# A change to a kernel

A Trainium2 kernel in Tile. Each change is traced through the code before it is run; then its result is given, and at the end why.

## The inputs

From the reference program:

~~~python
D_MODEL = 2048
BATCH = 1
SEQ = 256
DEPTH = 1
CTX_LEN = 256
GRID_W = 64
N_MIXERS = 3
MIXER_NA = 0
MIXER_GMLP = 1
MIXER_CONV = 2
NA_HEADS = 16
HEAD_DIM = D_MODEL // NA_HEADS
WIN_H = 8
WIN_W = 16
QROWS = 2
GM_WIDTH = 2 * D_MODEL
GM_GROUPS = 16
GM_GROUP_DIM = GM_WIDTH // GM_GROUPS
GM_CHUNK = 128
FFN_DIM = 5504
N_MOD = 6
EPS = 1e-6
kernel_name = 'hybrid_na_gmlp_shortconv_dit_block'
_drawn_inputs = setup_inputs
def setup_inputs(seed: int = 0) -> dict:
    key = jax.random.key(seed)
    keys = iter(jax.random.split(key, 40))
    def nrm(shape, s):
        return jax.random.normal(next(keys), shape, jnp.float32) * s
    d = D_MODEL
    n_na = len(range(MIXER_NA, DEPTH, N_MIXERS))
    n_gm = len(range(MIXER_GMLP, DEPTH, N_MIXERS))
    n_sc = len(range(MIXER_CONV, DEPTH, N_MIXERS))
    return {
        'x': nrm((BATCH, SEQ, d), 1.0),
        'c': nrm((BATCH, d), 1.0),
        'ctx': nrm((BATCH, CTX_LEN, d), 1.0),
        'c_ctx': nrm((d,), 1.0),
        'norm_mix_g': 1.0 + nrm((DEPTH, d), 0.1),
        'norm_ffn_g': 1.0 + nrm((DEPTH, d), 0.1),
        'w_ada': nrm((DEPTH, d, N_MOD * d), 0.5 * d ** -0.5),
        'b_ada': nrm((DEPTH, N_MOD * d), 0.02),
        'na_w_qkv': nrm((n_na, d, 3 * d), d ** -0.5),
        'na_q_g': 1.0 + nrm((n_na, HEAD_DIM), 0.1),
        'na_k_g': 1.0 + nrm((n_na, HEAD_DIM), 0.1),
        'na_rpb': nrm((n_na, NA_HEADS, 2 * WIN_H - 1, 2 * WIN_W - 1), 0.2),
        'na_w_o': nrm((n_na, d, d), d ** -0.5),
        'gm_w_in': nrm((n_gm, d, 2 * GM_WIDTH), d ** -0.5),
        'gm_v_g': 1.0 + nrm((n_gm, GM_WIDTH), 0.1),
        'gm_w_s': nrm((n_gm, GM_GROUPS, GM_CHUNK, GM_CHUNK), GM_CHUNK ** -0.5),
        'gm_b_s': 1.0 + nrm((n_gm, GM_GROUPS, GM_CHUNK), 0.1),
        'gm_w_out': nrm((n_gm, GM_WIDTH, d), GM_WIDTH ** -0.5),
        'sc_w_in': nrm((n_sc, d, 3 * d), d ** -0.5),
        'sc_conv_w': nrm((n_sc, 3, d), 3 ** -0.5),
        'sc_w_out': nrm((n_sc, d, d), d ** -0.5),
        'ffn_w_up': nrm((DEPTH, d, 2 * FFN_DIM), d ** -0.5),
        'ffn_conv_w': nrm((DEPTH, 3, 2 * FFN_DIM), 3 ** -0.5),
        'ffn_conv_b': nrm((DEPTH, 2 * FFN_DIM), 0.02),
        'ffn_w_down': nrm((DEPTH, FFN_DIM, d), FFN_DIM ** -0.5),
    }
def setup_inputs(seed=0):
    import zlib
    import numpy as np
    out = dict(_drawn_inputs(seed))
    spreads = {}
    factors = {'norm_mix_g': 8.0,
     'b_ada': 3.006,
     'na_q_g': 8.0,
     'na_k_g': 8.0,
     'na_rpb': 8.0,
     'ffn_conv_b': 24.931,
     'norm_ffn_g': 4.387}
    for name, (base, spread) in spreads.items():
        noise = np.random.default_rng([zlib.crc32(name.encode()), seed]).standard_normal(out[name].shape)
        drawn = base * np.exp(spread * noise) if base else spread * noise
        out[name] = __import__('jax').numpy.asarray(drawn.astype(out[name].dtype))
    for name, factor in factors.items():
        out[name] = (out[name] * factor).astype(out[name].dtype)
    return out
~~~

## The kernel

This version passes the check below. Lines that stand in the diff are not repeated here, as marked.

~~~python
# ... lines 1 to 3 stand in the diff
from concourse import mybir
from concourse._compat import with_exitstack
from concourse.masks import make_identity
F32 = mybir.dt.float32
F32R = mybir.dt.float32r
AF = mybir.ActivationFunctionType
ALU = mybir.AluOpType
AX = mybir.AxisListType
P = 128
D = 2048
T = 256
KD = D // P
NH = 16
HD = 128
GRID = 64
WIN = 16
# ... lines 20 to 26 stand in the diff
S_CW = 162
S_CB = S_CW + 3 * 2 * KF
S_END = S_CB + 2 * KF
@with_exitstack
def block_kernel(
    ctx: ExitStack,
    tc: tile.TileContext,
    xT: bass.AP,
    ctxT: bass.AP,
    small: bass.AP,
    rpb: bass.AP,
    w_ada: bass.AP,
    w_qkv: bass.AP,
    w_o: bass.AP,
    w_up: bass.AP,
    w_down: bass.AP,
    out: bass.AP,
):
    nc = tc.nc
    cp = ctx.enter_context(tc.tile_pool(name="cp", bufs=1))
    wp = ctx.enter_context(tc.tile_pool(name="wp", bufs=1))
    big = ctx.enter_context(tc.tile_pool(name="big", bufs=1))
    ps = ctx.enter_context(tc.tile_pool(name="ps", bufs=1, space=bass.MemoryType.PSUM))
    dp = ctx.enter_context(tc.tile_pool(name="dp", bufs=1, space=bass.MemoryType.DRAM))
    def pj():
        return ps.tile([P, CH], F32, tag="pj", name="pj", bufs=6)
    def ms():
        return ps.tile([P, CH], F32, tag="ms", name="ms", bufs=2)
    sm = cp.tile([P, S_END], F32, name="sm")
    nc.sync.dma_start(sm, small)
    ident = cp.tile([P, P], F32, name="ident")
    make_identity(nc, ident)
    ones = cp.tile([P, P], F32, name="ones")
    nc.gpsimd.memset(ones, 1.0)
    mhalf = cp.tile([P, 4], F32, name="mhalf")
    nc.gpsimd.memset(mhalf, -0.5)
    sel = cp.tile([P, 2], F32, name="sel")
    nc.vector.tensor_copy(sel, ident[:, 0:2])
    for g in range(1, 4):
        nc.vector.tensor_add(sel, sel, ident[:, 32 * g : 32 * g + 2])
    maskt = cp.tile([P, GRID], F32, name="maskt")
    nc.gpsimd.memset(maskt, 0.0)
    for half in range(2):
        rows = slice(GRID * half, GRID * half + GRID)
        lo = maskt[rows, 0 : GRID - WIN]
        nc.gpsimd.affine_select(
            out=lo, in_=lo, pattern=[[1, GRID - WIN]], compare_op=ALU.is_ge, fill=NEG,
            base=WIN // 2, channel_multiplier=-1,
        )
        hi = maskt[rows, WIN:GRID]
        nc.gpsimd.affine_select(
# ... lines 78 to 87 stand in the diff
    kg = sm[:, S_KG : S_KG + 1]
    shT = cp.tile([P, KD, 2], F32, name="shT")
    gsT = cp.tile([P, KD, 2], F32, name="gsT")
    g1T = cp.tile([P, KD], F32, name="g1T")
    sh2T = cp.tile([P, KD], F32, name="sh2T")
    gs2T = cp.tile([P, KD], F32, name="gs2T")
# ... lines 94 to 115 stand in the diff
        r = pool.tile([P, 4], F32, tag=name + "r", name=name + "r", bufs=2)
        t = pool.tile([P, 4], F32, tag=name + "t", name=name + "t", bufs=2)
        nc.gpsimd.tensor_tensor(out=r[:, :n], in0=v, in1=mhalf[:, :n], op=ALU.pow)
        nc.vector.tensor_mul(t[:, :n], r[:, :n], r[:, :n])
        nc.vector.tensor_mul(t[:, :n], t[:, :n], v)
        nc.vector.tensor_scalar(
            out=t[:, :n], in0=t[:, :n], scalar1=-0.5, scalar2=1.5, op0=ALU.mult, op1=ALU.add
# ... lines 123 to 135 stand in the diff
        )
        r = rsqrt_newton(pool, v[:, :nb], nb, name)
# ... lines 138 to 333 stand in the diff
                nc.tensor.matmul(sp, qh[:, h4, tq], kl[:, h4, :], start=False, stop=False)
# ... lines 335 to 448 stand in the diff
        )
        nc.vector.scalar_tensor_tensor(
            out=y[:, 1:], in0=z[:, : T - 1], scalar=sm[:, cw : cw + 1], in1=y[:, 1:],
            op0=ALU.mult, op1=ALU.add,
        )
        nc.vector.scalar_tensor_tensor(
            out=y[:, : T - 1], in0=z[:, 1:], scalar=sm[:, cw + 2 : cw + 3], in1=y[:, : T - 1],
# ... lines 456 to 491 stand in the diff
    import concourse.tile as _tile
    from concourse import mybir as _mybir
    from concourse.bass_utils import run_bass_kernel_spmd as _run
    a = {k: _np.asarray(v) for k, v in inputs.items()}
    def cols(v):
        return _np.asarray(v).reshape(-1, P).T
    c2 = _np.stack([cols(a["c"][0]), cols(a["c_ctx"])], axis=2).reshape(P, 2 * KD)
    cw = _np.stack([cols(a["ffn_conv_w"][0, i]) for i in range(3)], axis=2).reshape(P, -1)
    small = _np.concatenate(
        [
            c2, cols(a["norm_mix_g"][0]), cols(a["norm_ffn_g"][0]), cols(a["b_ada"][0]),
            cols(a["na_q_g"][0]), cols(a["na_k_g"][0]), cw, cols(a["ffn_conv_b"][0]),
        ],
        axis=1,
# ... lines 506 to 512 stand in the diff
    nc = _bacc.Bacc("TRN2", target_bir_lowering=False, num_devices=1)
    args = [
        nc.dram_tensor(k, v.shape, _mybir.dt.from_np(v.dtype), kind="ExternalInput").ap()
# ... lines 516 to 522 stand in the diff
~~~

## The check

Each version is built for the chip and then run in the instruction-level simulator with its race detector on. The run must end, and the outputs must be finite and agree with the reference within bounds. A version can fail by a data race, a semaphore race, a deadlock, NaN or inf, wrong values, a read of memory that it has not written, or a refusal by the build. The simulator fills memory that was never written with NaN and refuses most reads of bytes that still belong to an earlier tile. Tile gives a tile its slot at its first write; tiles of one tag take their slots in the order in which the code first writes them, while other ready work may be reordered; a deadlock over slots is found when the kernel is built. The race detector takes semaphore waits and drains, with what follows from them, as order. Queue order serves between TensorE's matmuls and transposes, except in the row-tile case below; on another engine it does not order a compute instruction's write after an earlier compute instruction's read, whatever the distance. It also counts as data races, when nothing orders them, two engines on one PSUM bank and 32-partition quadrant, reads included; two matmuls from different row tiles of one tiling mode into one bank and quadrant; and two Pool instructions in which different Q7 cores both read or both write the same 16 partitions, the cores being counted from each operand's start partition. A wait on an engine's compute instruction covers its earlier compute instructions. Most reads of SBUF or PSUM bytes last written under another tensor's name are refused, padding included.

## Change 1, to the kernel above

~~~diff
--- before.py
+++ after.py
@@ -1,3 +1,4 @@
+from collections import deque
 from contextlib import ExitStack
 import concourse.bass as bass
 import concourse.tile as tile
@@ -20,7 +21,8 @@
 FF = 5504
 KF = FF // P
 CH = 512
-KT = 4
+KT = 2
+WA = 3
 EPS = 1e-6
 NEG = -1e30
 S_C, S_GM, S_GF, S_B, S_QG, S_KG = 0, 32, 48, 64, 160, 161
@@ -78,10 +80,9 @@
             out=hi, in_=hi, pattern=[[-1, GRID - WIN]], compare_op=ALU.is_ge, fill=NEG,
             base=WIN // 2 - 1 - WIN, channel_multiplier=1,
         )
-    s32 = cp.tile([P, KD, 32], F32, name="s32")
-    nc.vector.memset(s32, 0.0)
+    sT = cp.tile([P, KD, 2], F32, name="sT")
     nc.scalar.activation(
-        s32[:, :, 0:2], sm[:, S_C : S_C + 32].rearrange("p (k two) -> p k two", two=2), AF.Silu
+        sT, sm[:, S_C : S_C + 32].rearrange("p (k two) -> p k two", two=2), AF.Silu
     )
     qg = cp.tile([P, 1], F32, name="qg")
     nc.vector.tensor_scalar_mul(qg, sm[:, S_QG : S_QG + 1], HD ** -0.5)
@@ -94,22 +95,25 @@
     g2T = cp.tile([P, KD], F32, name="g2T")
     NDR, REP = 7, 66
     rp = cp.tile([NH * NDR, 31], F32, name="rp")
-    for h in range(NH):
-        nc.sync.dma_start(rp[NDR * h : NDR * h + NDR, :], rpb[h, 4 : 4 + NDR, :])
-    def wload(src, k0, kn, c0, cn):
-        w = wp.tile([P, KT, CH], F32, tag="wr", name="wr", bufs=4)
-        nc.sync.dma_start(
+    nc.scalar.dma_start(rp, rpb)
+    def wload(src, k0, kn, c0, cn, pool=None):
+        if pool:
+            w, eng = pool.tile([P, KT, CH], F32, tag="wa", name="wa", bufs=WA), nc.sync
+        else:
+            w, eng = wp.tile([P, KT, CH], F32, tag="wr", name="wr", bufs=5), nc.sync
+        eng.dma_start(
             w[:, :kn, :cn],
             src[k0 * P : (k0 + kn) * P, c0 : c0 + cn].rearrange("(k p) f -> p k f", p=P),
         )
         return w
-    def wsplit(w, k0, kn, cn):
-        hi = wp.tile([P, 2, CH], F32R, tag="wh", name="wh", bufs=2)
-        lo = wp.tile([P, 2, CH], F32R, tag="wl", name="wl", bufs=2)
-        nc.scalar.copy(hi[:, :kn, :cn], w[:, k0 : k0 + kn, :cn])
+    def wpair(src, k0, kn, c0, cn):
+        w = wload(src, k0, kn, c0, cn)
+        hi = wp.tile([P, KT, CH], F32R, tag="wh", name="wh", bufs=2)
+        lo = wp.tile([P, KT, CH], F32R, tag="wl", name="wl", bufs=2)
+        nc.scalar.copy(hi[:, :kn, :cn], w[:, :kn, :cn])
         nc.vector.tensor_tensor(
-            out=lo[:, :kn, :cn], in0=w[:, k0 : k0 + kn, :cn],
-            in1=hi[:, :kn, :cn].bitcast(F32), op=ALU.subtract,
+            out=lo[:, :kn, :cn], in0=w[:, :kn, :cn], in1=hi[:, :kn, :cn].bitcast(F32),
+            op=ALU.subtract,
         )
         return hi, lo
     def rsqrt_newton(pool, v, n, name):
@@ -123,13 +127,7 @@
         )
         nc.vector.tensor_mul(r[:, :n], r[:, :n], t[:, :n])
         return r[:, :n]
-    def rstd_rows(pool, acc, nb, name):
-        sp = ms()
-        for b in range(nb):
-            nc.tensor.matmul(
-                sp[:, b : b + 1], acc[:, b * P : (b + 1) * P], ones[:, 0:1], start=(b == 0),
-                stop=(b == nb - 1), skip_group_check=True,
-            )
+    def rstd_rows(pool, sp, nb, name):
         v = pool.tile([P, 4], F32, tag=name + "v", name=name + "v")
         nc.vector.tensor_scalar(
             out=v[:, :nb], in0=sp[:, :nb], scalar1=1.0 / D, scalar2=EPS, op0=ALU.mult, op1=ALU.add
@@ -138,196 +136,292 @@
         dg = pool.tile([P, 4, P], F32, tag=name + "d", name=name + "d")
         for b in range(nb):
             nc.vector.tensor_scalar_mul(dg[:, b, :], ident, r[:, b : b + 1])
-        bp = ms()
+        bp = pj()
         nc.tensor.matmul(
             bp[:, : nb * P], ones, dg[:, :nb, :].rearrange("p b t -> p (b t)"), start=True, stop=True
         )
         rb = pool.tile([P, nb * P], F32, tag=name + "b", name=name + "b")
         nc.vector.tensor_copy(rb, bp[:, : nb * P])
         return rb
-    def ada_cols(pool, i, c, dst, bias_only, gcol=None):
-        acc = pool.tile([P, CH], F32, tag="acc", name="acc", bufs=2)
-        for q in range(KD // KT):
-            w = wload(w_ada, q * KT, KT, i * D + c * CH, CH)
-            for k in range(KT):
-                kt = q * KT + k
-                s = s32[:, kt, 0:1]
-                if kt == 0:
-                    nc.vector.tensor_scalar_mul(acc, w[:, k, :], s)
-                else:
-                    nc.vector.scalar_tensor_tensor(
-                        out=acc, in0=w[:, k, :], scalar=s, in1=acc, op0=ALU.mult, op1=ALU.add
-                    )
-        sp = ms()
-        for b in range(4):
-            nc.tensor.matmul(
-                sp[:, b : b + 1], acc[:, b * P : (b + 1) * P], ones[:, 0:1], start=(b == 0),
-                stop=(b == 3), skip_group_check=True,
-            )
-        d = dst[:, 4 * c : 4 * c + 4]
-        nc.vector.tensor_add(d, sp[:, 0:4], sm[:, S_B + i * KD + 4 * c : S_B + i * KD + 4 * c + 4])
-        if not bias_only:
-            nc.vector.scalar_tensor_tensor(
-                out=d, in0=d, scalar=1.0, in1=sm[:, gcol + 4 * c : gcol + 4 * c + 4],
-                op0=ALU.add, op1=ALU.mult,
-            )
-    oT = big.tile([P, NH, T], F32, tag="row", name="oT")
-    hctx = ExitStack()
-    hp = hctx.enter_context(tc.tile_pool(name="hp", bufs=1))
-    hh = hp.tile([P, KD, 2 * T], F32R, name="hh")
-    hl = hp.tile([P, KD, 2 * T], F32R, name="hl")
-    xctx = ExitStack()
-    xp = xctx.enter_context(tc.tile_pool(name="xp", bufs=1))
-    xa = xp.tile([P, KD, 2 * T], F32, name="xa")
-    nc.sync.dma_start(xa[:, :, 0:T], xT.rearrange("(k p) t -> p k t", p=P))
-    nc.sync.dma_start(xa[:, :, T : 2 * T], ctxT.rearrange("(k p) t -> p k t", p=P))
-    rpx = xp.tile([NH * NDR, REP, 31], F32, name="rpx")
-    nc.gpsimd.tensor_copy(rpx, rp.unsqueeze(1).to_broadcast([NH * NDR, REP, 31]))
-    rpd = dp.tile([NH * NDR, REP * 31], F32, name="rpd")
-    nc.scalar.dma_start(rpd, rpx.rearrange("p a b -> p (a b)"))
-    sacc = xp.tile([P, 2 * T], F32, name="sacc")
-    for kt in range(KD):
-        if kt == 0:
-            nc.scalar.activation(sacc, xa[:, kt, :], AF.Square)
-        else:
-            sq = xp.tile([P, 2 * T], F32, tag="sq", name="sq", bufs=2)
-            nc.scalar.activation(sq, xa[:, kt, :], AF.Square)
-            nc.vector.tensor_add(sacc, sacc, sq)
-    rb = rstd_rows(xp, sacc, 4, "x")
-    for kt in range(KD):
-        nc.vector.tensor_mul(xa[:, kt, :], xa[:, kt, :], rb)
-    kps = [pj() for _ in range(4)]
-    qps = [pj() for _ in range(2)]
-    def nat_quarter(psl, q, c0):
-        w = wload(w_qkv, q * KT, KT, c0, CH)
-        for half in range(2):
-            wh, wl = wsplit(w, half * 2, 2, CH)
-            for tt, pt in enumerate(psl):
-                ts = slice(tt * P, (tt + 1) * P)
-                for k in range(2):
-                    kt = q * KT + half * 2 + k
-                    first, last = kt == 0, kt == KD - 1
-                    nc.tensor.matmul(pt, hh[:, kt, ts], wh[:, k, :], start=first, stop=False)
-                    nc.tensor.matmul(pt, hh[:, kt, ts], wl[:, k, :], start=False, stop=False)
-                    nc.tensor.matmul(pt, hl[:, kt, ts], wh[:, k, :], start=False, stop=last)
-    for j in range(KD // KT):
-        blk = slice(4 * j, 4 * j + 4)
-        for which in range(2):
-            ap_ = ms()
-            for q in range(KD // KT):
-                w = wload(w_ada, q * KT, KT, which * D + j * CH, CH)
+    class Pieces(deque):
+        credit = 0.0
+        def tick(self, rate):
+            self.credit += rate
+            while self.credit >= 1.0:
+                self.credit -= 1.0
+                if self:
+                    self.popleft()()
+        def drain(self):
+            while self:
+                self.popleft()()
+    def ahead(pieces, n):
+        pieces = list(pieces)
+        def piece(i):
+            if i == 0:
+                for load, _ in pieces[:n]:
+                    load()
+            if i + n < len(pieces):
+                pieces[i + n][0]()
+            pieces[i][1]()
+        return [lambda i=i: piece(i) for i in range(len(pieces))]
+    ada, side = Pieces(), Pieces()
+    def ada_tasks(pool, i, c, dst, gcol=None):
+        st = {}
+        def load(q):
+            st[q] = wload(w_ada, q * KT, KT, i * D + c * CH, CH, pool)
+        def part(q):
+            def run():
+                if q == 0:
+                    st["acc"] = pool.tile([P, CH], F32, tag="acc", name="acc", bufs=1)
+                acc = st["acc"]
+                w = st[q]
                 for k in range(KT):
-                    nc.tensor.matmul(
-                        ap_[32 * k : 32 * k + 32, :], s32[:, q * KT + k, :], w[:, k, :],
-                        start=(q == 0), stop=(q == KD // KT - 1), tile_position=(0, 32 * k),
-                    )
-            ev = xp.tile([P, CH], F32, tag="ev", name="ev", bufs=2)
-            nc.scalar.copy(ev, ap_)
+                    s = sT[:, q * KT + k, 0:1]
+                    first = q == 0 and k == 0
+                    dst = acc if first else w[:, k, :]
+                    if k == 0:
+                        nc.vector.tensor_scalar_mul(dst, w[:, k, :], s)
+                    else:
+                        nc.scalar.mul(dst, w[:, k, :], s)
+                    if not first:
+                        nc.gpsimd.tensor_add(acc, acc, w[:, k, :])
+                if q == KD // KT - 1:
+                    finish()
+            return run
+        def finish():
             sp = ms()
             for b in range(4):
                 nc.tensor.matmul(
-                    sp[:, 2 * b : 2 * b + 2], ev[:, b * P : (b + 1) * P], sel, start=(b == 0),
-                    stop=(b == 3), skip_group_check=True,
-                )
-            dst = (shT, gsT)[which][:, blk, :]
-            bcol = S_B + which * KD + 4 * j
+                    sp[:, b : b + 1], st["acc"][:, b * P : (b + 1) * P], ones[:, 0:1],
+                    start=(b == 0), stop=(b == 3), skip_group_check=True,
+                )
+            d = dst[:, 4 * c : 4 * c + 4]
+            bc = S_B + i * KD + 4 * c
+            nc.vector.tensor_add(d, sp[:, 0:4], sm[:, bc : bc + 4])
+            if gcol is not None:
+                nc.vector.scalar_tensor_tensor(
+                    out=d, in0=d, scalar=1.0, in1=sm[:, gcol + 4 * c : gcol + 4 * c + 4],
+                    op0=ALU.add, op1=ALU.mult,
+                )
+        return [(lambda q=q: load(q), part(q)) for q in range(KD // KT)]
+    hp = ctx.enter_context(tc.tile_pool(name="hp", bufs=1))
+    hh = hp.tile([P, KD, 2 * T], F32R, tag="hh", name="hh")
+    hl = hp.tile([P, KD, 2 * T], F32R, tag="hl", name="hl")
+    kctx = ExitStack()
+    kv = kctx.enter_context(tc.tile_pool(name="kv", bufs=1))
+    xctx = ExitStack()
+    xp = xctx.enter_context(tc.tile_pool(name="xp", bufs=1))
+    s32 = xp.tile([P, KD, 32], F32, name="s32")
+    nc.vector.memset(s32, 0.0)
+    nc.scalar.copy(s32[:, :, 0:2], sT)
+    xx = big.tile([P, KD, 2 * T], F32, tag="row", name="xx")
+    xl, xc = xx[:, :, :T], xx[:, :, T:]
+    for part in range(4):
+        ks = slice(part * KD // 4, (part + 1) * KD // 4)
+        nc.sync.dma_start(xl[:, ks, :], xT.rearrange("(k p) t -> p k t", p=P)[:, ks, :])
+        nc.sync.dma_start(xc[:, ks, :], ctxT.rearrange("(k p) t -> p k t", p=P)[:, ks, :])
+    rpx = xp.tile([P, 4 * CH], F32, tag="wx", name="rpx", bufs=3)
+    rpv = rpx[: NH * NDR, : REP * 31]
+    nc.gpsimd.tensor_copy(
+        rpv.rearrange("p (a b) -> p a b", b=31), rp.unsqueeze(1).to_broadcast([NH * NDR, REP, 31])
+    )
+    rpd = dp.tile([NH * NDR, REP * 31], F32, name="rpd")
+    nc.scalar.dma_start(rpd, rpv)
+    sacc = None
+    for kt in range(KD):
+        sq = xp.tile([P, 2 * T], F32, tag="sq", name="sq", bufs=2)
+        nc.scalar.activation(sq, xx[:, kt, :], AF.Square)
+        if sacc is None:
+            sacc = sq
+        else:
+            nacc = xp.tile([P, 2 * T], F32, tag="sacc", name="sacc", bufs=2)
+            nc.vector.tensor_add(nacc, sacc, sq)
+            sacc = nacc
+    sums = pj()
+    for b in range(4):
+        nc.tensor.matmul(
+            sums[:, b : b + 1], sacc[:, b * P : (b + 1) * P], ones[:, 0:1],
+            start=(b == 0), stop=(b == 3), skip_group_check=True,
+        )
+    rb = rstd_rows(xp, sums, 4, "x")
+    def nat(psl, tt0, w, kt0, first, last):
+        wh, wl = w
+        for i, pt in enumerate(psl):
+            ts = slice((tt0 + i) * P, (tt0 + i + 1) * P)
+            for k in range(2):
+                kt = kt0 + k
+                a, z = first and k == 0, last and k == 1
+                nc.tensor.matmul(pt, hh[:, kt, ts], wh[:, k, :], start=a, stop=False)
+                nc.tensor.matmul(pt, hh[:, kt, ts], wl[:, k, :], start=False, stop=False)
+                nc.tensor.matmul(pt, hl[:, kt, ts], wh[:, k, :], start=False, stop=z)
+            side.tick(0.75)
+    def project(c0, nt):
+        psl = [pj() for _ in range(nt)]
+        for kt in range(0, KD, KT):
+            nat(psl, 0, wpair(w_qkv, kt, KT, c0, CH), kt, kt == 0, kt == KD - KT)
+            ada.tick(0.425 * nt)
+        return psl
+    kps = [pj() for _ in range(4)]
+    GR = 256
+    NB = GR // P
+    def ada_step(j, work=()):
+        ap_ = ms()
+        for q in range(4):
+            if q < len(work):
+                work[q]()
+            w = xp.tile([P, 4, 2, GR], F32, tag="wx", name="wx", bufs=3)
+            for which in range(2):
+                c0 = which * D + j * GR
+                nc.sync.dma_start(
+                    w[:, :, which, :],
+                    w_ada[q * CH : (q + 1) * CH, c0 : c0 + GR].rearrange("(k p) f -> p k f", p=P),
+                )
+            for k in range(4):
+                nc.tensor.matmul(
+                    ap_[32 * k : 32 * k + 32, :], s32[:, 4 * q + k, :],
+                    w[:, k, :, :].rearrange("p a b -> p (a b)"),
+                    start=(q == 0), stop=(q == 3), tile_position=(0, 32 * k),
+                )
+        for piece in work[4:]:
+            piece()
+        ev = xp.tile([P, CH], F32, tag="ev", name="ev")
+        nc.scalar.copy(ev, ap_)
+        sp = ms()
+        for b in range(2 * NB):
+            nc.tensor.matmul(
+                sp[:, 2 * b : 2 * b + 2], ev[:, b * P : (b + 1) * P], sel, start=(b == 0),
+                stop=(b == 2 * NB - 1), skip_group_check=True,
+            )
+        blk = slice(NB * j, NB * j + NB)
+        for which, dst in ((0, shT), (1, gsT)):
+            bcol = S_B + which * KD + NB * j
             nc.vector.tensor_tensor(
-                out=dst, in0=sp[:, 0:8].rearrange("p (b two) -> p b two", two=2),
-                in1=sm[:, bcol : bcol + 4].unsqueeze(2).to_broadcast([P, 4, 2]), op=ALU.add,
+                out=dst[:, blk, :],
+                in0=sp[:, 2 * NB * which : 2 * NB * (which + 1)].rearrange("p (b two) -> p b two", two=2),
+                in1=sm[:, bcol : bcol + NB].unsqueeze(2).to_broadcast([P, NB, 2]), op=ALU.add,
             )
-            if which == 1:
+        nc.vector.scalar_tensor_tensor(
+            out=gsT[:, blk, :], in0=gsT[:, blk, :], scalar=1.0,
+            in1=sm[:, S_GM + NB * j : S_GM + NB * j + NB].unsqueeze(2).to_broadcast([P, NB, 2]),
+            op0=ALU.add, op1=ALU.mult,
+        )
+        for kt in range(NB * j, NB * j + NB):
+            for st, x_ in ((0, xl), (1, xc)):
+                t = slice(st * T, (st + 1) * T)
                 nc.vector.scalar_tensor_tensor(
-                    out=dst, in0=dst, scalar=1.0,
-                    in1=sm[:, S_GM + 4 * j : S_GM + 4 * j + 4].unsqueeze(2).to_broadcast([P, 4, 2]),
-                    op0=ALU.add, op1=ALU.mult,
-                )
-        for kt in range(4 * j, 4 * j + 4):
-            for st in range(2):
-                t = slice(st * T, (st + 1) * T)
-                nc.scalar.activation(
-                    xa[:, kt, t], xa[:, kt, t], AF.Identity,
-                    bias=shT[:, kt, st : st + 1], scale=gsT[:, kt, st : st + 1],
-                )
-            nc.vector.tensor_copy(hh[:, kt, :], xa[:, kt, :])
-            nc.vector.tensor_tensor(
-                out=hl[:, kt, :], in0=xa[:, kt, :], in1=hh[:, kt, :].bitcast(F32), op=ALU.subtract
-            )
-        nat_quarter(kps, j, D)
-        nat_quarter(qps, j, 0)
+                    out=x_[:, kt, :], in0=x_[:, kt, :], scalar=gsT[:, kt, st : st + 1], in1=rb[:, t],
+                    op0=ALU.mult, op1=ALU.mult,
+                )
+                sh = shT[:, kt, st : st + 1]
+                nc.scalar.activation(hh[:, kt, t], x_[:, kt, :], AF.Identity, bias=sh)
+                nc.vector.scalar_tensor_tensor(
+                    out=hl[:, kt, t], in0=x_[:, kt, :], scalar=sh, in1=hh[:, kt, t].bitcast(F32),
+                    op0=ALU.add, op1=ALU.subtract,
+                )
+    vsum = kv.tile([P, 4, CH], F32, tag="kh", name="vsum")
+    qsum = kv.tile([P, 4, CH], F32, tag="kl", name="qsum")
+    def first_products(j):
+        kt0 = NB * j
+        st = {}
+        def k_pair(h0):
+            if h0 == 0:
+                st["k"] = wpair(w_qkv, kt0, NB, D, CH)
+            nat(kps[h0 : h0 + 2], h0, st["k"], kt0, j == 0, kt0 == KD - NB)
+        def acc_pair(c0, acc, h0):
+            if h0 == 0:
+                st[c0] = wpair(w_qkv, kt0, NB, c0, CH)
+            pr_ = [pj() for _ in range(2)]
+            nat(pr_, h0, st[c0], kt0, True, True)
+            for i in range(2):
+                if j == 0:
+                    nc.scalar.copy(acc[:, h0 + i, :], pr_[i])
+                else:
+                    nc.vector.tensor_add(acc[:, h0 + i, :], acc[:, h0 + i, :], pr_[i])
+        return [
+            lambda: k_pair(0), lambda: k_pair(2), lambda: acc_pair(2 * D, vsum, 0),
+            lambda: acc_pair(2 * D, vsum, 2), lambda: acc_pair(0, qsum, 0),
+        ]
+    ada_step(0)
+    for j in range(KD // NB):
+        work = first_products(j)
+        if j + 1 < KD // NB:
+            ada_step(j + 1, work)
+        else:
+            for piece in work:
+                piece()
     xctx.close()
+    om = big.tile([P, NH, 2 * T], F32R, tag="row", name="om")
     actx = ExitStack()
     ap = actx.enter_context(tc.tile_pool(name="ap", bufs=1))
+    def row2k(name):
+        return ap.tile([P, CH], F32, tag="r2", name=name, bufs=3)
     def norm_transpose(pt, gcol, dh, dl, t0):
-        sq = ap.tile([P, CH], F32, tag="sq", name="sq")
-        nc.scalar.activation(sq, pt, AF.Square)
         ss = ap.tile([P, 4], F32, tag="ss", name="ss", bufs=2)
-        nc.vector.tensor_reduce(
-            out=ss, in_=sq.rearrange("p (h d) -> p h d", d=HD), axis=AX.X, op=ALU.add
-        )
+        qn = row2k("qn")
+        for h in range(4):
+            hc = slice(h * HD, (h + 1) * HD)
+            nc.scalar.activation(qn[:, hc], pt[:, hc], AF.Square, accum_out=ss[:, h : h + 1])
         nc.vector.tensor_scalar(
             out=ss, in0=ss, scalar1=1.0 / HD, scalar2=EPS, op0=ALU.mult, op1=ALU.add
         )
         r = rsqrt_newton(ap, ss, 4, "n")
-        qn = ap.tile([P, 4, HD], F32, tag="qn", name="qn", bufs=2)
         nc.vector.tensor_tensor(
-            out=qn, in0=pt.rearrange("p (h d) -> p h d", d=HD),
+            out=qn.rearrange("p (h d) -> p h d", d=HD), in0=pt.rearrange("p (h d) -> p h d", d=HD),
             in1=r.unsqueeze(2).to_broadcast([P, 4, HD]), op=ALU.mult,
         )
         tp = ms()
         for h in range(4):
-            nc.tensor.transpose(tp[:, h * P : (h + 1) * P], qn[:, h, :], ident)
+            nc.tensor.transpose(tp[:, h * P : (h + 1) * P], qn[:, h * HD : (h + 1) * HD], ident)
         tpv = tp.rearrange("p (h t) -> p h t", t=P)
         nc.scalar.activation(dh[:, :, t0 : t0 + P], tpv, AF.Copy, scale=gcol)
         nc.vector.scalar_tensor_tensor(
             out=dl[:, :, t0 : t0 + P], in0=tpv, scalar=gcol,
             in1=dh[:, :, t0 : t0 + P].bitcast(F32), op0=ALU.mult, op1=ALU.subtract,
         )
-    for g in range(4):
-        if g:
-            kps = [pj() for _ in range(4)]
-            for q in range(KD // KT):
-                nat_quarter(kps, q, D + g * CH)
-        kh = ap.tile([P, 4, 2 * T], F32R, tag="kh", name="kh")
-        kl = ap.tile([P, 4, 2 * T], F32R, tag="kl", name="kl")
+    def split_k(kps):
+        kh = kv.tile([P, 4, 2 * T], F32R, tag="kh", name="kh")
+        kl = kv.tile([P, 4, 2 * T], F32R, tag="kl", name="kl")
         for tt in range(4):
             norm_transpose(kps[tt], kg, kh, kl, tt * P)
-        if g:
-            qps = [pj() for _ in range(2)]
-            for q in range(KD // KT):
-                nat_quarter(qps, q, g * CH)
+        return kh, kl
+    def split_q(qps):
         qh = ap.tile([P, 4, T], F32R, tag="qh", name="qh")
         ql = ap.tile([P, 4, T], F32R, tag="ql", name="ql")
         for tt in range(2):
             norm_transpose(qps[tt], qg, qh, ql, tt * P)
+        return qh, ql
+    def split_v(vps):
         vh = ap.tile([P, 4, CH], F32R, tag="vh", name="vh")
         vl = ap.tile([P, 4, CH], F32R, tag="vl", name="vl")
-        def project_v():
-            vps = [pj() for _ in range(4)]
-            for q in range(KD // KT):
-                nat_quarter(vps, q, 2 * D + g * CH)
-            for tt in range(4):
-                nc.scalar.copy(vh[:, tt, :], vps[tt])
-                nc.vector.tensor_tensor(
-                    out=vl[:, tt, :], in0=vps[tt], in1=vh[:, tt, :].bitcast(F32), op=ALU.subtract
-                )
-        for h4 in range(4):
+        for tt in range(4):
+            nc.scalar.copy(vh[:, tt, :], vps[tt])
+            nc.vector.tensor_tensor(
+                out=vl[:, tt, :], in0=vps[tt], in1=vh[:, tt, :].bitcast(F32), op=ALU.subtract
+            )
+        return vh, vl
+    def attention(g, q, k, v):
+        (qh, ql), (kh, kl), (vh, vl) = q, k, v
+        def head(h4):
             h = 4 * g + h4
-            bt = ap.tile([P, 6, GRID], F32, tag="bt", name="bt", bufs=2)
-            for half in range(2):
-                nc.sync.dma_start(
-                    bt[GRID * half : GRID * half + GRID],
-                    bass.AP(
-                        rpd.tensor,
-                        rpd.offset + (h * NDR + 1 - half) * REP * 31 + 15,
-                        [[30, GRID], [REP * 31, 6], [1, GRID]],
-                    ),
-                )
-            nc.gpsimd.tensor_tensor(
-                out=bt, in0=bt, in1=maskt.unsqueeze(1).to_broadcast([P, 6, GRID]), op=ALU.add
-            )
-            pth = ap.tile([P, 4, T], F32R, tag="pth", name="pth")
-            ptl = ap.tile([P, 4, T], F32R, tag="ptl", name="ptl")
-            for qt in range(2):
+            st = {}
+            def scores(qt):
+                if qt == 0:
+                    st["bt"] = ap.tile([P, 6, GRID], F32, tag="bt", name="bt", bufs=2)
+                    for half in range(2):
+                        nc.gpsimd.dma_start(
+                            st["bt"][GRID * half : GRID * half + GRID],
+                            bass.AP(
+                                rpd.tensor,
+                                rpd.offset + (h * NDR + 1 - half) * REP * 31 + 15,
+                                [[30, GRID], [REP * 31, 6], [1, GRID]],
+                            ),
+                        )
+                    nc.gpsimd.tensor_tensor(
+                        out=st["bt"], in0=st["bt"],
+                        in1=maskt.unsqueeze(1).to_broadcast([P, 6, GRID]), op=ALU.add,
+                    )
+                    st["ph"] = ap.tile([P, 4, T], F32R, tag="pth", name="pth")
+                    st["pl"] = ap.tile([P, 4, T], F32R, tag="ptl", name="ptl")
                 tq = slice(qt * P, (qt + 1) * P)
                 sp = ms()
                 nc.tensor.matmul(sp, qh[:, h4, tq], kh[:, h4, :], start=True, stop=False)
@@ -335,114 +429,156 @@
                 nc.tensor.matmul(sp, ql[:, h4, tq], kh[:, h4, :], start=False, stop=True)
                 s0 = 2 - 2 * qt
                 nc.vector.tensor_add(
-                    sp[:, :T], sp[:, :T], bt[:, s0 : s0 + 4, :].rearrange("p a b -> p (a b)")
+                    sp[:, :T], sp[:, :T],
+                    st["bt"][:, s0 : s0 + 4, :].rearrange("p a b -> p (a b)"),
                 )
                 nm = ap.tile([P, 1], F32, tag="nm", name="nm", bufs=2)
                 nc.vector.tensor_reduce(out=nm, in_=sp, axis=AX.X, op=ALU.max, negate=True)
-                pr = ap.tile([P, 2 * T], F32, tag="pr", name="pr", bufs=2)
+                pr = row2k("pr")
                 rs = ap.tile([P, 1], F32, tag="rs", name="rs", bufs=2)
                 nc.scalar.activation(pr, sp, AF.Exp, bias=nm, accum_out=rs)
                 nc.vector.reciprocal(rs, rs)
-                nc.vector.tensor_scalar_mul(pr, pr, rs)
-                tp = ms()
+                nc.scalar.mul(pr, pr, rs)
+                st[qt] = pr
+            def turn(qt):
+                tq = slice(qt * P, (qt + 1) * P)
+                pr, tp = st[qt], ms()
                 for kt in range(4):
                     nc.tensor.transpose(
                         tp[:, kt * P : (kt + 1) * P], pr[:, kt * P : (kt + 1) * P], ident
                     )
                 tpv = tp.rearrange("p (k q) -> p k q", q=P)
-                nc.scalar.copy(pth[:, :, tq], tpv)
+                nc.scalar.copy(st["ph"][:, :, tq], tpv)
                 nc.vector.tensor_tensor(
-                    out=ptl[:, :, tq], in0=tpv, in1=pth[:, :, tq].bitcast(F32), op=ALU.subtract
-                )
-            if h4 == 0:
-                project_v()
-            op = ms()
-            hc = slice(h4 * HD, (h4 + 1) * HD)
-            for kt in range(4):
-                nc.tensor.matmul(op[:, :T], vh[:, kt, hc], pth[:, kt, :], start=(kt == 0), stop=False)
-                nc.tensor.matmul(op[:, :T], vh[:, kt, hc], ptl[:, kt, :], start=False, stop=False)
-                nc.tensor.matmul(op[:, :T], vl[:, kt, hc], pth[:, kt, :], start=False, stop=(kt == 3))
-            nc.scalar.copy(oT[:, h, :], op[:, :T])
-        for c in range(4):
-            if g < 3:
-                (
-                    lambda: ada_cols(ap, 2, c, g1T, True),
-                    lambda: ada_cols(ap, 3, c, sh2T, True),
-                    lambda: ada_cols(ap, 4, c, gs2T, False, S_GF),
-                )[g]()
-    actx.close()
-    hctx.close()
-    def proj(src, kn, c0, cn, mov):
+                    out=st["pl"][:, :, tq], in0=tpv, in1=st["ph"][:, :, tq].bitcast(F32),
+                    op=ALU.subtract,
+                )
+            def weigh():
+                ph, pl, op = st["ph"], st["pl"], ms()
+                hc = slice(h4 * HD, (h4 + 1) * HD)
+                for kt in range(4):
+                    nc.tensor.matmul(
+                        op[:, :T], vh[:, kt, hc], ph[:, kt, :], start=(kt == 0), stop=False
+                    )
+                    nc.tensor.matmul(op[:, :T], vh[:, kt, hc], pl[:, kt, :], start=False, stop=False)
+                    nc.tensor.matmul(
+                        op[:, :T], vl[:, kt, hc], ph[:, kt, :], start=False, stop=(kt == 3)
+                    )
+                nc.scalar.copy(om[:, h, :T], op[:, :T])
+                nc.vector.tensor_tensor(
+                    out=om[:, h, T:], in0=op[:, :T], in1=om[:, h, :T].bitcast(F32), op=ALU.subtract
+                )
+            return scores, turn, weigh
+        out = []
+        heads = [head(h4) for h4 in range(4)]
+        for h4, (scores, turn, weigh) in enumerate(heads):
+            out += [lambda f=scores: f(0), lambda f=scores: f(1)]
+            if h4:
+                out.append(heads[h4 - 1][2])
+            out += [lambda f=turn: f(0), lambda f=turn: f(1)]
+        out.append(heads[3][2])
+        return out
+    cols = [ada_tasks(ap, 2, c, g1T) for c in range(4)]
+    cols += [ada_tasks(ap, 3, c, sh2T) for c in range(4)]
+    cols += [ada_tasks(ap, 4, c, gs2T, S_GF) for c in range(4)]
+    ada.extend(ahead(sum(cols, []), WA - 1))
+    v = split_v([vsum[:, tt, :] for tt in range(4)])
+    q = split_q([qsum[:, tt, :] for tt in range(2)])
+    k = split_k(kps)
+    for g in range(4):
+        side.extend(attention(g, q, k, v))
+        if g < 3:
+            kps = project(D + (g + 1) * CH, 4)
+            side.drain()
+            k = split_k(kps)
+            q = split_q(project((g + 1) * CH, 2))
+            v = split_v(project(2 * D + (g + 1) * CH, 4))
+    ada.drain()
+    def proj(src, kn, c0, cn, mov, tick, k_lo=0, k_hi=None, pts=None):
         nb = cn // P
-        pts = [pj() for _ in range(nb)]
-        for k0 in range(0, kn, KT):
-            w = wload(src, k0, min(KT, kn - k0), c0, cn)
-            for s0 in range(k0, min(k0 + KT, kn), 2):
-                n = min(2, kn - s0)
-                wh, wl = wsplit(w, s0 - k0, n, cn)
-                for b in range(nb):
-                    bs = slice(b * P, (b + 1) * P)
-                    for k in range(n):
-                        kt = s0 + k
-                        nc.tensor.matmul(
-                            pts[b], wh[:, k, bs], mov[:, kt, :], start=(kt == 0), stop=False
-                        )
-                        nc.tensor.matmul(
-                            pts[b][:, :T], wl[:, k, bs], mov[:, kt, :T], start=False,
-                            stop=(kt == kn - 1),
-                        )
+        pts = pts or [pj() for _ in range(nb)]
+        for k0 in range(k_lo, k_hi or kn, KT):
+            n = min(KT, kn - k0)
+            wh, wl = wpair(src, k0, n, c0, cn)
+            for b in range(nb):
+                bs = slice(b * P, (b + 1) * P)
+                for k in range(n):
+                    kt = k0 + k
+                    nc.tensor.matmul(
+                        pts[b], wh[:, k, bs], mov(kt, slice(0, 2 * T)), start=(kt == 0), stop=False
+                    )
+                    nc.tensor.matmul(
+                        pts[b][:, :T], wl[:, k, bs], mov(kt, slice(0, T)), start=False,
+                        stop=(kt == kn - 1),
+                    )
+            tick()
         return pts
-    octx = ExitStack()
-    ow = octx.enter_context(tc.tile_pool(name="ow", bufs=1))
-    om = ow.tile([P, NH, 2 * T], F32R, name="om")
-    xr = ow.tile([P, KD, T], F32, name="xr")
-    nc.sync.dma_start(xr, xT.rearrange("(k p) t -> p k t", p=P))
-    for h in range(NH):
-        nc.scalar.copy(om[:, h, :T], oT[:, h, :])
-        nc.vector.tensor_tensor(
-            out=om[:, h, T:], in0=oT[:, h, :], in1=om[:, h, :T].bitcast(F32), op=ALU.subtract
-        )
-    x1 = big.tile([P, KD, T], F32, tag="row", name="x1")
-    sacc2 = ow.tile([P, T], F32, name="sacc2")
+    hx = hp.tile([P, 2 * KD, T], F32R, tag="hl", name="hx")
+    x1 = hx[:, :KD, :].bitcast(F32)
+    nc.sync.dma_start(x1, xT.rearrange("(k p) t -> p k t", p=P))
+    sacc2 = ap.tile([P, CH], F32, tag="acc", name="sacc2")[:, :T]
+    omv = lambda kt, c: om[:, kt, c]
     for c in range(4):
-        pts = proj(w_o, NH, c * CH, CH, om)
+        pts = None
+        if c == 0:
+            pts = proj(w_o, NH, 0, CH, omv, lambda: side.tick(2.5), 0, 12)
+            side.drain()
+        pts = proj(w_o, NH, c * CH, CH, omv, lambda: None, 0 if c else 12, NH, pts)
         for b in range(4):
             db = 4 * c + b
-            t = ow.tile([P, T], F32, tag="t", name="t", bufs=2)
-            u = ow.tile([P, T], F32, tag="u", name="u", bufs=2)
+            tu = row2k("tu")
+            t, u = tu[:, :T], tu[:, T:]
             nc.scalar.copy(t, pts[b][:, T:])
             nc.vector.tensor_add(u, pts[b][:, :T], t)
             nc.vector.scalar_tensor_tensor(
-                out=x1[:, db, :], in0=u, scalar=g1T[:, db : db + 1], in1=xr[:, db, :],
+                out=x1[:, db, :], in0=u, scalar=g1T[:, db : db + 1], in1=x1[:, db, :],
                 op0=ALU.mult, op1=ALU.add,
             )
             if db == 0:
                 nc.scalar.activation(sacc2, x1[:, db, :], AF.Square)
             else:
-                sq2 = ow.tile([P, T], F32, tag="sq2", name="sq2", bufs=2)
-                nc.scalar.activation(sq2, x1[:, db, :], AF.Square)
-                nc.vector.tensor_add(sacc2, sacc2, sq2)
-    rb2 = rstd_rows(cp, sacc2, 2, "y")
-    octx.close()
+                nc.scalar.activation(t, x1[:, db, :], AF.Square)
+                nc.vector.tensor_add(sacc2, sacc2, t)
+    sums2 = ms()
+    for b in range(2):
+        nc.tensor.matmul(
+            sums2[:, b : b + 1], sacc2[:, b * P : (b + 1) * P], ones[:, 0:1], start=(b == 0),
+            stop=(b == 1), skip_group_check=True,
+        )
+    actx.close()
+    kctx.close()
     fp = ctx.enter_context(tc.tile_pool(name="fp", bufs=1))
-    hf = fp.tile([P, KD, 2 * T], F32R, name="hf")
-    act = fp.tile([P, KF, 2 * T], F32R, name="act")
+    rb2 = rstd_rows(fp, sums2, 2, "y")
+    hf = hp.tile([P, KD, 2 * T], F32R, tag="hh", name="hf")
+    act0 = big.tile([P, KD, 2 * T], F32R, tag="row", name="act0")
+    act2 = fp.tile([P, KF - 24, 2 * T], F32R, name="act2")
+    def act(f, c):
+        if f < 16:
+            return act0[:, f, c]
+        if f < 24:
+            i = KD + 2 * (f - 16)
+            return hx[:, i : i + 2, :].rearrange("p a t -> p (a t)")[:, c]
+        return act2[:, f - 24, c]
     for kt in range(KD):
         t = fp.tile([P, T], F32, tag="t", name="t", bufs=2)
-        nc.vector.tensor_mul(t, x1[:, kt, :], rb2)
-        nc.scalar.activation(
-            t, t, AF.Identity, bias=sh2T[:, kt : kt + 1], scale=gs2T[:, kt : kt + 1]
-        )
-        nc.scalar.copy(hf[:, kt, :T], t)
-        nc.vector.tensor_tensor(
-            out=hf[:, kt, T:], in0=t, in1=hf[:, kt, :T].bitcast(F32), op=ALU.subtract
-        )
-    def conv(pt, f):
+        nc.vector.scalar_tensor_tensor(
+            out=t, in0=x1[:, kt, :], scalar=gs2T[:, kt : kt + 1], in1=rb2,
+            op0=ALU.mult, op1=ALU.mult,
+        )
+        sh = sh2T[:, kt : kt + 1]
+        nc.scalar.activation(hf[:, kt, :T], t, AF.Identity, bias=sh)
+        nc.vector.scalar_tensor_tensor(
+            out=hf[:, kt, T:], in0=t, scalar=sh, in1=hf[:, kt, :T].bitcast(F32),
+            op0=ALU.add, op1=ALU.subtract,
+        )
+    def drop(pt):
         t = fp.tile([P, T], F32, tag="t", name="t", bufs=2)
-        z = fp.tile([P, T], F32, tag="z", name="z", bufs=2)
-        y = fp.tile([P, T], F32, tag="y", name="y", bufs=2)
+        z = fp.tile([P, T], F32, tag="z", name="z", bufs=4)
         nc.scalar.copy(t, pt[:, T:])
         nc.vector.tensor_add(z, pt[:, :T], t)
+        return z
+    def conv(z, f):
+        y = fp.tile([P, T], F32, tag="y", name="y", bufs=3)
         cw = S_CW + 3 * f
         nc.scalar.activation(
             y, z, AF.Identity, bias=sm[:, S_CB + f : S_CB + f + 1], scale=sm[:, cw + 1 : cw + 2]
@@ -456,36 +592,64 @@
             op0=ALU.mult, op1=ALU.add,
         )
         return y
-    for ci, c0 in enumerate(range(0, FF, CH)):
+    gates = {}
+    def gate(y, f):
+        gates[f] = fp.tile([P, T], F32, tag="gt", name="gt", bufs=5)
+        nc.scalar.activation(gates[f], y, AF.Silu)
+    def up(y, f):
+        nc.vector.tensor_mul(y, y, gates[f])
+        nc.scalar.copy(act(f, slice(0, T)), y)
+        nc.vector.tensor_tensor(
+            out=act(f, slice(T, 2 * T)), in0=y, in1=act(f, slice(0, T)).bitcast(F32),
+            op=ALU.subtract,
+        )
+    def feature(pt, f, fn, fc):
+        st = {}
+        def a():
+            st["z"] = drop(pt)
+        def b():
+            st["y"] = conv(st["z"], fc)
+        def c():
+            fn(st["y"], f)
+        return a, b, c
+    banks = []
+    def bank():
+        banks.append(0)
+        return ms() if (len(banks) - 1) % 8 >= 6 else pj()
+    def tick():
+        side.tick(1.6)
+        ada.tick(0.25)
+    ada.extend(ahead(sum([ada_tasks(fp, 5, c, g2T) for c in range(4)], []), WA - 1))
+    hfv = lambda kt, c: hf[:, kt, c]
+    for c0 in range(0, FF, CH):
         cn = min(CH, FF - c0)
-        gates = []
-        for b, pt in enumerate(proj(w_up, KD, c0, cn, hf)):
-            y = conv(pt, c0 // P + b)
-            gt = fp.tile([P, T], F32, tag="gt", name="gt", bufs=4)
-            nc.scalar.activation(gt, y, AF.Silu)
-            gates.append(gt)
-        for b, pt in enumerate(proj(w_up, KD, FF + c0, cn, hf)):
-            f = c0 // P + b
-            y = conv(pt, KF + f)
-            nc.vector.tensor_mul(y, y, gates[b])
-            nc.scalar.copy(act[:, f, :T], y)
-            nc.vector.tensor_tensor(
-                out=act[:, f, T:], in0=y, in1=act[:, f, :T].bitcast(F32), op=ALU.subtract
-            )
-        if 1 <= ci < 5:
-            ada_cols(fp, 5, ci - 1, g2T, True)
+        for c1, fn, o in ((c0, gate, 0), (FF + c0, up, KF)):
+            pts = proj(w_up, KD, c1, cn, hfv, tick, pts=[bank() for _ in range(4)][: cn // P])
+            side.drain()
+            parts = []
+            for b, pt in enumerate(pts):
+                f = c0 // P + b
+                parts.append(feature(pt, f, fn, o + f))
+            for i in range(len(parts) + 2):
+                for j, step in ((i, 0), (i - 1, 1), (i - 2, 2)):
+                    if 0 <= j < len(parts):
+                        side.append(parts[j][step])
+    ada.drain()
+    def finish(db, pt):
+        z = drop(pt)
+        nc.vector.scalar_tensor_tensor(
+            out=x1[:, db, :], in0=z, scalar=g2T[:, db : db + 1], in1=x1[:, db, :],
+            op0=ALU.mult, op1=ALU.add,
+        )
+        nc.sync.dma_start(out[db * P : (db + 1) * P, :], x1[:, db, :])
     for c in range(4):
-        for b, pt in enumerate(proj(w_down, KF, c * CH, CH, act)):
-            db = 4 * c + b
-            t = fp.tile([P, T], F32, tag="t", name="t", bufs=2)
-            z = fp.tile([P, T], F32, tag="z", name="z", bufs=2)
-            nc.scalar.copy(t, pt[:, T:])
-            nc.vector.tensor_add(z, pt[:, :T], t)
-            nc.vector.scalar_tensor_tensor(
-                out=x1[:, db, :], in0=z, scalar=g2T[:, db : db + 1], in1=x1[:, db, :],
-                op0=ALU.mult, op1=ALU.add,
-            )
-            nc.sync.dma_start(out[db * P : (db + 1) * P, :], x1[:, db, :])
+        pts = proj(
+            w_down, KF, c * CH, CH, act, lambda: side.tick(0.8), pts=[bank() for _ in range(4)]
+        )
+        side.drain()
+        for b, pt in enumerate(pts):
+            side.append(lambda db=4 * c + b, pt=pt: finish(db, pt))
+    side.drain()
 def kernel(**inputs):
     import numpy as _np
     import concourse.bacc as _bacc
@@ -506,7 +670,7 @@
     )
     arrays = {
         "in_xT": a["x"][0].T, "in_ctxT": a["ctx"][0].T, "in_small": small,
-        "in_rpb": a["na_rpb"][0], "in_w_ada": a["w_ada"][0], "in_w_qkv": a["na_w_qkv"][0],
+        "in_rpb": a["na_rpb"][0][:, 4:11].reshape(-1, 31), "in_w_ada": a["w_ada"][0], "in_w_qkv": a["na_w_qkv"][0],
         "in_w_o": a["na_w_o"][0], "in_w_up": a["ffn_w_up"][0], "in_w_down": a["ffn_w_down"][0],
     }
     arrays = {k: _np.ascontiguousarray(v) for k, v in arrays.items()}
@@ -516,7 +680,7 @@
         for k, v in arrays.items()
     ]
     args.append(nc.dram_tensor("out_dram", (D, T), _mybir.dt.float32, kind="ExternalOutput").ap())
-    with _tile.TileContext(nc) as tc:
+    with _tile.TileContext(nc, linearize=True) as tc:
         block_kernel(tc, *args)
     r = _run(nc, [arrays], core_ids=[0])
     return _np.ascontiguousarray(r.results[0]["out_dram"].T)[None]
~~~

### Trace

1. The hunks, in order.
   - KT goes from 4 to 2, and WA=3 is new.
   - `sT` replaces `s32` in `cp`.
   - One rpb DMA is issued on scalar, with the host slicing rows 4:11.
   - `wload` gets a `wa` tag (3 bufs); `wr` has 5 bufs. `wpair` replaces `wsplit`.
   - `rstd_rows` takes its sums, and its broadcast bank moves to `pj`.
   - `Pieces` queues `ada` and `side` interleave work, and `ada_tasks` sums on Pool.
   - `ada_step`, `first_products`, `vsum`/`qsum` (tags kh/kl), tag `r2`, the split attention, and `om`/`act0` on tag row.
   - `hx` on tag hl, `hf` on tag hh, `bank()` mixing pj and ms, feature pieces, and `linearize=True`.

2. SBUF in bytes.
   - cp: 2048+512+512+32+32+256+128+32+128+128+4·64+128 = 4192.
   - wp: 20480+8192+8192 = 36864. big: 32768. hp: 65536. Base: 139360.
   - kv adds 16384, giving 155744.
   - xp: 2048+24576+4096+4096+160+2048+2048+2048 = 41120, giving 196864.
   - ap: 6144+64+128+8192+16384+3072+8192+128+12288+2048 = 56640, giving 212384.
   - fp over the base: 160+2048+1024+38912+2048+4096+3072+5120+12288+2048 = 70816, giving 210176.
   - The Trainium skill gives 224 KiB less 16 KiB, about 208 KiB. The ap phase is a few hundred bytes under that, so it fits but is tight.

3. First phase, PSUM. `sums` and `bp` are read before `kps`. `kps` then takes four pj, and each `acc_pair` takes two and evacuates them at once: six in all. `ada_step` holds `ap_` on ms while `work` pieces use pj only; `side` is empty there, so `side.tick(0.75)` pops nothing. Then `sp` is the second ms. Two slots suffice.

4. `ada_step` values. `ev` has columns 0..255 for shift and 256..511 for scale; `sp[:, 4*which : 4*which+4]` matches b=0,1 and b=2,3. Input tile 4q+k goes to rows 32k, and `sel` adds the four groups. `hh` = x·gs·rb+sh and `hl` is the remainder, as before. `rpx` writes 112 rows of 2046 columns and the DMA reads exactly `rpv`.

5. Does `kh` in `split_k` wait on a later reader of `vsum`? `split_v` and `split_q` precede `split_k(kps)`, so vsum and qsum are fully read first. `qsum[:, 2:4]` is never written and never read.

6. Attention slots. The order per head is scores 0, scores 1, the previous `weigh`, turn 0, turn 1. pth/ptl have one buffer each; `weigh` of the previous head reads them before turn 0 writes the new ones. Two `pr` live at once fit three `r2`. `side.drain()` stands before `split_k`, so kh, qh and vh are replaced only after their readers. For w_o the first call reads om heads 0..11, and `side.drain()` comes before heads 12..15 are read.

7. `ahead(..., WA - 1)`: piece 0 loads 0, 1 and 2, then runs 0; piece 1 loads 3 into the slot that piece 0 released. Three slots hold. `acc` is renewed at q==0, after the previous `finish()`.

8. Reuse of hl by `hx`: the last read of hl is the V projection at g=2, ahead of the x1 DMA. The act part of `hx` starts at index 16, beyond x1. `sacc2` takes tag acc after `ada.drain()`.

9. FFN banks. `return ms() if (len(banks) - 1) % 8 >= 6 else pj()` with four calls per projection gives: projection 1, calls 0–3, four pj; projection 2, calls 4–7, two pj and two ms; projection 3 four pj; projection 4 two pj and two ms. Every even projection holds both slots of `bufs=2` in tag ms, from its k0=0 matmuls (`start=(kt == 0)`) until `drop(pt)` has read them. Those drops are appended to `side` only after `proj` returns, and run in the next projection.

10. Who else asks for ms then? `tick()` calls `ada.tick(0.25)`, and the last piece of each column calls `finish()`, whose `sp = ms()` is written by matmuls. Does one land in an even projection? There are 8 ticks per projection (k0 = 0, 2, ..., 14) and 8 pieces per column (KD//KT). Piece 8 is popped when r+0.25n reaches 8, r being credit left over in [0,1). So n is 29 to 32.

11. Leftover credit: `ada.tick(0.425 * nt)` adds 13.6+6.8+13.6 = 34 per group, 102 in all, so r is near 0 or just under 1 by rounding; `drain` does not alter it. n is then 32 or 29. Ticks 25–32 all belong to projection 4, which holds both ms slots. The later columns finish at about ticks 64, 96 and 128, in projections 8, 12 and 16, also even.

12. Can a slot be freed before `finish()` writes `sp`? In `tick`, `side.tick(1.6)` pops only the features of projection 3, whose banks are pj. The drops of projection 4 are traced after this `finish()`. `linearize=True` names program order for the schedule. Even with order kept only per engine, the DVE would have to run `nc.vector.tensor_add(d, sp[:, 0:4], ...)` before the `nc.vector.tensor_add(z, pt[:, :T], t)` that releases the bank. So `sp` waits for a release that comes after it. If ready work could still be moved ahead, projection 4's drops could pass; the printed `linearize=True` speaks against that, though its builder code is not printed.

13. The rest. Features of one projection are drained before the next set is appended, so the pj banks rotate properly. z has four buffers, y three, gt five, against lifetimes of at most three, three and four plus one. Pool reads only SBUF. Nothing earlier fails on paper.

14. Weighing: the tight SBUF sum fits. The slot cycle on tag ms in the fourth w_up projection follows from fixed counts on any program-order schedule and is found at build, before any run. The forecast is a deadlock over PSUM slots; the remaining doubt is how strictly the builder keeps program order.

Verdict before the run: it deadlocks (chance of passing: 17 in 100).

### Result

The version deadlocked.

~~~text
DeadlockException: Deadlock detected!
Tile ms_7173 (needed by I-7174, InstMatmult from kernel.py::194) is waiting for a slot of tag 'ms' (without tag= or offset=, a tile's tag is its name) of pool 'ps' (bufs=2); all of that tag's slots are held by ms_7019, ms_7020.
If the tiles on a line above must be live at the same time, raise bufs= for their tag or give some of them another tag.
  line 683, in kernel: with _tile.TileContext(nc, linearize=True) as tc:
~~~

## Trying a fix

Steps 9 to 12 found this fault: `ms_7173` is the `sp` that a matmul of `ada_tasks`' `finish()` writes, and `ms_7019` and `ms_7020` are the fourth w_up projection's two ms banks. With `linearize=True` kept, the repair must give `sp` a bank whose release is traced earlier; tag pj has one.

~~~diff
--- before.py
+++ after.py
@@ -190,5 +190,5 @@
             return run
         def finish():
-            sp = ms()
+            sp = pj()
             for b in range(4):
                 nc.tensor.matmul(
~~~

In w_up, own and undropped pj banks number at most six. `side.tick(1.6)` precedes `ada.tick(0.25)` and pops at least one drop, always of a pj bank, so `sp` finds a slot and frees it at once. In attention a projection holds at most four. Space is unchanged. What remains is a later value or race fault that the failed build hid. Chance of passing: 84 in 100.

The patched version was refused by the build.

~~~text
DOES NOT COMPILE: [INTERNAL_ERROR] [NCC_INLA001] Unhandled exception with message: === BIR verification failed ===
Reason: Instruction output is consumed by FP32r matmult I-11548 but is not rounded to FP32r
Instruction: I-5209
Opcode: DMACopy
Instruction Source: (DMACopy: I-5209)Source Kernel "kernel:"File "kernel.py",line 518
Output index: 0
Argument AP:
Access Pattern: [[8192,128],[256,16],[1,256]]
Offset: 0
Memory Location: {hx_5208}@SB<0,123104>(128x32768)#Internal DebugInfo: <hx_5208||[128, 32, 256]>
[cut]
~~~

### A second try, on top of the first

The first try closed its fault: the slots no longer deadlock, and a fault which the failed build hid now shows. The message names DMACopy I-5209, which writes `hx_5208` from offset 0: 16 rows of 256 columns, the load of `x1 = hx[:, :KD, :].bitcast(F32)`. FP32r matmult I-11548 reads the same tensor, likely in w_down through `act`, where f 16 to 23 give rows 16 to 31. The byte ranges are disjoint, so the verifier seems to judge by tensor. The change's `hx` line joined the two uses. The repair needs a float32 `x1` and an FP32r part under separate names, in the same bytes. Splitting `hl` into halves of 8·512·4 = 16384 bytes supplies both slots; `x1` needs 16·256·4 = 16384. Among the printed lines, the other FP32r tiles are written through FP32r outputs.

~~~diff
--- before.py
+++ after.py
@@ -207,5 +207,8 @@
     hp = ctx.enter_context(tc.tile_pool(name="hp", bufs=1))
     hh = hp.tile([P, KD, 2 * T], F32R, tag="hh", name="hh")
-    hl = hp.tile([P, KD, 2 * T], F32R, tag="hl", name="hl")
+    hl = [
+        hp.tile([P, KD // 2, 2 * T], F32R, tag="hl" + str(i), name="hl" + str(i))
+        for i in range(2)
+    ]
     kctx = ExitStack()
     kv = kctx.enter_context(tc.tile_pool(name="kv", bufs=1))
@@ -254,5 +257,7 @@
                 nc.tensor.matmul(pt, hh[:, kt, ts], wh[:, k, :], start=a, stop=False)
                 nc.tensor.matmul(pt, hh[:, kt, ts], wl[:, k, :], start=False, stop=False)
-                nc.tensor.matmul(pt, hl[:, kt, ts], wh[:, k, :], start=False, stop=z)
+                nc.tensor.matmul(
+                    pt, hl[kt // 8][:, kt % 8, ts], wh[:, k, :], start=False, stop=z
+                )
             side.tick(0.75)
     def project(c0, nt):
@@ -316,5 +321,6 @@
                 nc.scalar.activation(hh[:, kt, t], x_[:, kt, :], AF.Identity, bias=sh)
                 nc.vector.scalar_tensor_tensor(
-                    out=hl[:, kt, t], in0=x_[:, kt, :], scalar=sh, in1=hh[:, kt, t].bitcast(F32),
+                    out=hl[kt // 8][:, kt % 8, t], in0=x_[:, kt, :], scalar=sh,
+                    in1=hh[:, kt, t].bitcast(F32),
                     op0=ALU.add, op1=ALU.subtract,
                 )
@@ -514,6 +520,5 @@
             tick()
         return pts
-    hx = hp.tile([P, 2 * KD, T], F32R, tag="hl", name="hx")
-    x1 = hx[:, :KD, :].bitcast(F32)
+    x1 = hp.tile([P, KD, T], F32, tag="hl0", name="x1")
     nc.sync.dma_start(x1, xT.rearrange("(k p) t -> p k t", p=P))
     sacc2 = ap.tile([P, CH], F32, tag="acc", name="sacc2")[:, :T]
@@ -552,4 +557,5 @@
     hf = hp.tile([P, KD, 2 * T], F32R, tag="hh", name="hf")
     act0 = big.tile([P, KD, 2 * T], F32R, tag="row", name="act0")
+    act1 = hp.tile([P, KD // 2, 2 * T], F32R, tag="hl1", name="act1")
     act2 = fp.tile([P, KF - 24, 2 * T], F32R, name="act2")
     def act(f, c):
@@ -557,6 +563,5 @@
             return act0[:, f, c]
         if f < 24:
-            i = KD + 2 * (f - 16)
-            return hx[:, i : i + 2, :].rearrange("p a t -> p (a t)")[:, c]
+            return act1[:, f - 16, c]
         return act2[:, f - 24, c]
     for kt in range(KD):
~~~

`x1` becomes a float32 tensor that no matmul reads, and `act1` gets only FP32r outputs, so the named write is no longer in the matmul's tensor. `hp` keeps 65536 bytes. Both halves of `hl` are last read in the V projection at g=2, before either successor is written. Remaining risks are a verifier that goes by address rather than tensor, and a race or value fault that the build refusal hid. Chance of passing: 83 in 100.

The patched version passed the check.

The pass confirms both repairs together for the check; the split alone was not run, nor the patched version on a chip. The patch cures the fault without added order; it gives up only one free `pj` bank at each column's end and `hl` as one tile.

The first forecast's "pops at least one drop, always of a `pj` bank" is false: in w_up projection 1 `side` is empty, with four banks held, and in odd projections from the third later drops free `ms` banks. In projections 4, 8, 12 and 16, where `finish()` runs, all the drops popped before it are of `pj` banks, so `sp` still finds a slot there.

## Why change 1 failed

Under program order, when all slots of its tag are held, a tile can take one only if the last use that frees it stands earlier in the code. That follows from slots given at the first write; `linearize=True` suggests that program order was kept. Before the change `proj` took only `pj` banks, so `ms` stayed free for `ada_cols`.

The build showed a second rule: an operand of an FP32r matmul that a DMA loads from a kernel input, as here from `xT`, must be written rounded to FP32r. The refused DMA and the matmul touched different rows of `hx`, so the test likely goes by tensor, as the pass after the split supports. Before the change `x1` was a float32 tile of its own on tag `row`, and `act` was an FP32r tile written only through FP32r outputs.

On a chip. The build stops while the instructions are being ordered, so no program exists and nothing reaches a chip.

The trace in hindsight. The forecast was right, by the right cause: steps 9 to 12 decided it. The message names `ms`, both slots held and a matmul.

Step 9 is false at one place: "Every even projection holds both slots". With `FF` = 5504 the last chunk has `cn` = 384, so `[: cn // P]` keeps three banks and projection 22 writes only one `ms` tile. The failure in projection 4 is untouched.

Step 11 left 29 or 32 open. Counting ids, five steps of 22, eight feature pieces (30) and two ada pieces (12) make 152, exactly 7021 to 7172, which fits tick 29, likely. Step 12 rested on a reading of `linearize=True` without the builder's code. The deadlock fits that reading, and the patched version passes with the option kept.

Step 13's "Nothing earlier fails on paper" missed the second fault. Step 8 checked that the two parts of `hx` do not overlap, which holds, but not that one of them is written as float32 in a tensor that FP32r matmuls read. Step 2's tight sum recounts the same, and no message raises a space error.

To carry over. When interleaved side work draws PSUM tiles from a tag that the main loop also fills, count the slots held at the tick where the side work first writes its tile, and check that their releasing reads stand earlier in the code when the build keeps program order. When one tile serves two uses, check the dtype of every write to it against an FP32r matmul that reads any part of it.
